# A change to a kernel

A Trainium2 kernel in raw Bass. Each change is traced through the code before it is run; then its result is given, and at the end why.

## The inputs

From the reference program:

~~~python
D_MODEL = 1024
BATCH = 1
SEQ = 512
DEPTH = 1
CHUNK = 64
Q_BLOCK = 128
FOX_HEADS = 8
FOX_HEAD_DIM = 64
FOX_WIDTH = FOX_HEADS * FOX_HEAD_DIM
DIFF_HEADS = 4
DIFF_HEAD_DIM = 64
DIFF_V_DIM = 2 * DIFF_HEAD_DIM
DIFF_WIDTH = DIFF_HEADS * DIFF_V_DIM
N_BRANCH = 2
IN_COLS = 3 * FOX_WIDTH + FOX_HEADS + 3 * DIFF_WIDTH + N_BRANCH * D_MODEL
N_GROUPS = 4
EXPERTS_PER_GROUP = 8
N_EXPERTS = N_GROUPS * EXPERTS_PER_GROUP
TOP_K_EXPERT = 2
D_EXPERT = D_MODEL // 2
MOE_BLOCK = 128
EPS = 1e-6
MIX_WIDTH = D_MODEL
NSA_WIDTH = MIX_WIDTH // 2
NSA_HEAD_DIM = 64
NSA_HEADS = NSA_WIDTH // NSA_HEAD_DIM
NSA_KV_HEADS = 2
NSA_GROUP = NSA_HEADS // NSA_KV_HEADS
NSA_KV_WIDTH = NSA_KV_HEADS * NSA_HEAD_DIM
CMP_STRIDE = 16
CMP_BLOCK = 2 * CMP_STRIDE
CMP_HIDDEN = 4 * NSA_HEAD_DIM
SEL_BLOCK = 64
N_SELECT = 16
WINDOW = 512
FORCED_SCORE = 1.0e4
MLSTM_WIDTH = MIX_WIDTH - NSA_WIDTH
MLSTM_HEADS = 4
MLSTM_V_DIM = MLSTM_WIDTH // MLSTM_HEADS
MLSTM_QK_DIM = MLSTM_V_DIM // 2
def setup_inputs(seed=0):
    out = dict(first_inputs(seed))
    for name, value in second_inputs(seed + 1).items():
        if name != "x":
            out[name + "_2"] = value
    return out
def setup_inputs(seed=0):
    import zlib
    import numpy as np
    out = dict(_drawn_inputs(seed))
    spreads = {}
    factors = {'lam_q1': 8.0,
     'g_subln': 2.99,
     'b_group': 6.534,
     'b_expert': 4.48,
     'g_final': 3.643,
     'cmp_pos_k_2': 64.0,
     'cmp_pos_v_2': 7.589,
     'conv_b_2': 6.98,
     'mlstm_norm_2': 3.799,
     'mix_norm_post_2': 3.595,
     'xattn_norm_pre_2': 4.37,
     'mem_norm_2': 2.757,
     'xattn_norm_post_2': 16.22,
     'ffn_norm_pre_2': 12.398,
     'ffn_norm_post_2': 24.637}
    for name, (base, spread) in spreads.items():
        noise = np.random.default_rng([zlib.crc32(name.encode()), seed]).standard_normal(out[name].shape)
        drawn = base * np.exp(spread * noise) if base else spread * noise
        out[name] = __import__('jax').numpy.asarray(drawn.astype(out[name].dtype))
    for name, factor in factors.items():
        out[name] = (out[name] * factor).astype(out[name].dtype)
    return out
~~~

## The kernel

This version passes the check below. Parts that the changes do not touch are left out, as marked.

~~~python
from contextlib import ExitStack
from itertools import chain
import numpy as np
import concourse.bass as bass
from concourse import mybir
F32 = mybir.dt.float32
FR = mybir.dt.float32r
U32 = mybir.dt.uint32
ALU = mybir.AluOpType
ACT = mybir.ActivationFunctionType
AX = mybir.AxisListType.X
NEG = -1.0e30
EPS = 1e-6
LAM_INIT = 0.8 - 0.6
CAP = 64
# ... lines 16 to 30 left out
CCOL = {"ident": (0, 128), "causal": (128, 256), "ones": (256, 384)}
# ... lines 32 to 81 left out
def build(nc, io):
    with ExitStack() as ctx:
        S = Signals(nc, ctx)
# ... lines 85 to 124 left out
        def thirds(ap, k):
            return ap.rearrange("p (k n) -> p k n", k=k)
        ident, ones = C("ident"), C("ones")
# ... lines 128 to 143 left out
        def scaled_free(nm, t):
            n = len(STAGED.get(nm, (halves, [TQ]))[0])
            return [("turned", nm, t - n, 1)] if t >= n else []
        def gained(nm, t, half):
# ... lines 148 to 163 left out
        def dense(job, name, c0, n, kc=8, k0=0, mode="F", group=None, at=None):
            e = len(entries) if at is None else at
            if mode == "F":
                step = min(n, 2048 // kc // 128 * 128)
                parts = [(slice(0, kc), slice(c, c + step)) for c in range(0, n, step)]
            else:
                step = 2048 // n
                parts = [(slice(k, k + step), slice(0, n)) for k in range(0, kc, step)]
            jobs[job] = [len(pieces) + m for m in range(len(parts))]
            for m, (ks, cs) in enumerate(parts):
                pieces.append((e, ks, cs, m == len(parts) - 1, group))
# ... lines 175 to 194 left out
        after = {n: moe_end + i for i, n in enumerate(("mk0", "nq", "cs", "mk1", "mqk", "ck", "wn", "mv", "cv"))}
# ... lines 196 to 240 left out
        def piece(p):
            e, ks, cs, _, _ = pieces[p]
            kc, n = ks.stop - ks.start, cs.stop - cs.start
# ... lines 244 to 259 left out
        rows = carve(10240, 1024)
        first_squares = carve(9216, 1024)
        frow, ftmp = rows[0:8, 0:512], rows[0:8, 512:1024]
        fz, zr = carve(8192, 1024)[0:8, 0:512], carve(8192, 1024)[0:8, 512:1024]
        diag = C("causal").rearrange("p (o n) -> p o n", o=1).broadcast_to([128, 4, 128])
# ... lines 265 to 315 left out
        XG = [carve(1024 * i, 1024) for i in range(2)]
        YO = halves
        XTF, HCOL = carve(2048, 1024).rearrange("p (k m n) -> p k m n", k=8, m=2), thirds(tq[:, 0:256], 4)
# ... lines 319 to 321 left out
        gain_moe = sb("gain_moe", 8)[:, :]
# ... lines 323 to 353 left out
        def row_of(ap, n, m):
            return ap[:, 0:n].rearrange("p (o n) -> p o n", o=1).broadcast_to([128, m, n])
# ... lines 356 to 399 left out
        r_z = zero_t[0:4, :].broadcast_to([4, 512])
# ... lines 401 to 421 left out
        def program(live):
# ... lines 423 to 426 left out
            def take(*key, hold=False, banks=None):
                banks = banks or pool[0]
                n = turn.get(banks, 0)
                while banks[n % len(banks)] in held:
                    n += 1
                turn[banks] = n + 1
                b = banks[n % len(banks)]
                if holder[b] is not None:
                    for w in pe_at(("free",) + holder[b]):
                        te.wait_ge(*w)
                holder[b], where[key] = key, b
                if hold:
                    held.add(b)
                return PS[b]
            def give(*key):
                held.discard(where[key])
            def bank(*key):
                return PS[where[key]]
# ... lines 445 to 486 left out
            def ve_lead_to(p):
                while led[0] <= p:
                    n = led[0]
                    led[0] += 1
                    e, ks, cs, last, _ = pieces[n]
# ... lines 492 to 494 left out
                    ve.tensor_tensor(lo, loaded(e)[:, ks, cs], hi.bitcast(F32), ALU.subtract).then_inc(
                        *ve_done("weights low", ("low", n), *([("entry used", e)] if last else [])))
            def se_lead_to(p):
                while led[1] <= p:
                    n = led[1]
                    led[1] += 1
                    e, ks, cs, _, _ = pieces[n]
# ... lines 502 to 504 left out
                    se.copy(hi, loaded(e)[:, ks, cs]).then_inc(*se_done("weights high", ("high", n)))
# ... lines 506 to 512 left out
            def beats_F(job, x, kc, n=512, banks=None):
                c = 0
                for p in jobs[job]:
                    hi, lo = piece(p)
                    for m in range(per_piece(job)):
# ... lines 518 to 520 left out
                        ms = slice(128 * m, 128 * m + 128)
# ... lines 522 to 530 left out
            def beats_C(job, x, banks=None):
                for i, p in enumerate(jobs[job]):
                    hi, lo = piece(p)
                    for t in range(4):
# ... lines 535 to 537 left out
                        ts = slice(128 * t, 128 * t + 128)
# ... lines 539 to 577 left out
            def pe_T(job, x, after=(), nt=4, tick=no_tick, early=None, behind=None):
# ... lines 579 to 581 left out
                for i, p in enumerate(names):
# ... lines 583 to 586 left out
                    for t in range(nt):
# ... lines 588 to 590 left out
                        ts = slice(128 * t, 128 * t + 128)
# ... lines 592 to 647 left out
            def pe_norm(nm, what, t, half=0):
                if what == "flip":
# ... lines 650 to 652 left out
                    for k in range(4):
                        kk = 4 * half + k
                        it = te.transpose(ps[:, 128 * k:128 * k + 128], scaled(nm, t)[:, 128 * kk:128 * kk + 128],
                                          ident)
                    it.then_inc(*pe_done("tiles turned", ("turned", nm, t, half)))
            def se_norm(nm, src3, nt, dst, what, t, half=0):
# ... lines 659 to 670 left out
                elif what == "flip":
                    for w in se_at(("gained", nm, t, half)):
                        se.wait_ge(*w)
                    se.copy(dst[0][:, 4 * half:4 * half + 4, 128 * t:128 * t + 128],
                            thirds(gained(nm, t, half), 4)).then_inc(
# ... lines 676 to 691 left out
            def ve_gain(nm, t, half):
                a, _ = PCOL[nm]
                gain = par[:, a + 4 * half:a + 4 * half + 4].rearrange("p (k o) -> p k o", o=1)\
                    .broadcast_to([128, 4, 128])
                for w in ve_at(("turned", nm, t, half), ("par",), *gained_free(nm, t, half)):
                    ve.wait_ge(*w)
                ve.tensor_tensor(thirds(gained(nm, t, half), 4), thirds(bank("norm", nm, t, half)[:, :], 4), gain,
                                 ALU.mult).then_inc(
                    *ve_done("tiles gained", ("gained", nm, t, half), ("free", "norm", nm, t, half)))
            def ve_norm_low(nm, dst, t):
# ... lines 702 to 704 left out
                ve.tensor_tensor(lo, thirds(gained(nm, t, 1), 4), hi.bitcast(F32), ALU.subtract).then_inc(
# ... lines 706 to 733 left out
            def ge_norm(nm, dst, what, t, half=0):
                if what == "flip" and half == 0:
# ... lines 736 to 738 left out
                    ge.tensor_tensor(lo, thirds(gained(nm, t, 0), 4), hi.bitcast(F32), ALU.subtract).then_inc(
                        *ge_done("tokens low by pool", ("normlow", nm, t, 0)))
            def pe_entry(nm, job, x, flips=(), tick=no_tick, stage=None):
                for half in range(2):
                    ts = slice(256 * half, 256 * half + 256)
                    for w in pe_at(*[("normlow", nm, t, h) for t in (2 * half, 2 * half + 1) for h in range(2)]):
                        te.wait_ge(*w)
                    for c in range(len(jobs[job]) * per_piece(job)):
# ... lines 747 to 749 left out
                        ms = slice(128 * m, 128 * m + 128)
# ... lines 751 to 786 left out
            def pe_turn(key, sc, chunks):
# ... lines 788 to 790 left out
                for n, (o, w_) in enumerate(chunks):
                    it = te.transpose(ps[0:w_, 128 * n:128 * n + 128], sc[:, o:o + w_], ident)
                it.then_inc(*pe_done("scores turned", ("turned",) + key))
            def se_turn(key, pt, chunks, freed):
                w_, m = chunks[0][1], 128 * len(chunks)
                for w in se_at(("turned",) + key, *freed):
                    se.wait_ge(*w)
                se.copy(pt[0:w_, 0:m], bank(*key)[0:w_, 0:m]).then_inc(
                    *se_done("turned copies", ("pt",) + key, ("free",) + key))
# ... lines 800 to 820 left out
            def ve_head_table(h, key, roots):
                ve.tensor_tensor(thirds(head_scratch[key][:, 512:1024], 4),
                                 ident.rearrange("p (o n) -> p o n", o=1).broadcast_to([128, 4, 128]),
                                 roots.rearrange("p (k o) -> p k o", o=1).broadcast_to([128, 4, 128]),
                                 ALU.mult).then_inc(*ve_done("head roots", ("headroots", key, h)))
            def ve_head(h, key, what, gain):
# ... lines 827 to 834 left out
                elif what == "times":
                    for w in ve_at(("headspread", key, h)):
                        ve.wait_ge(*w)
                    vstep(ve.scalar_tensor_tensor(o2, bank("head spread", key, h)[:, :], gain, o2, ALU.mult, ALU.mult),
# ... lines 839 to 848 left out
            def pe_row(key, h, row, heads):
                ps = take("row", key, h)
                mm(ps[:, :], ident[0:heads, h:h + 1].broadcast_to([heads, 128]), row, True, True).then_inc(
                    *pe_done("rows", ("row", key, h)))
# ... lines 853 to 857 left out
            def ge_row(key, h, tab):
                for w in ge_at(("rowed", key, h)):
                    ge.wait_ge(*w)
                ge.tensor_tensor(thirds(tab[1], 4), thirds(tab[0], 4), diag, ALU.add).then_inc(
                    *ge_done("masked rows", ("masked", key, h)))
# ... lines 863 to 883 left out
            def split8(key, part=slice(0, 8)):
                return [("lo8", key, c) for c in range(8)[part]]
            def sp_start():
# ... lines 887 to 903 left out
                sp.dma_start(io["vd"].rearrange("h (a e) n -> (h a) e n", e=8),
                             vr.rearrange("p (o n) -> p o n", o=1).broadcast_to([128, 8, 1024])).then_inc(
                    *sp_done("bias rows stored", ("vd",), by=16))
# ... lines 907 to 911 left out
            def ve_start():
# ... lines 913 to 932 left out
                ve.tensor_copy(thirds(rlx, 8), rl.rearrange("p (h o) -> p h o", o=1)
                               .broadcast_to([33, 8, 16])).then_inc(*ve_done("biases repeated", ("rlx",)))
# ... lines 935 to 960 left out
            EARLY = [("rows",), ("forget",), ("forget sum",), ("lambda",)]
            def pe_early(what):
                if what == "rows":
                    for half in range(2):
# ... lines 965 to 967 left out
                        mm(ps[:, :], rlx, oh[:, 512 * half:512 * half + 512], True, True).then_inc(
                            *pe_done("rows", ("vrow", half)))
# ... lines 970 to 983 left out
            def se_early(what):
                if what == "rows":
# ... lines 986 to 998 left out
            def ve_early(what):
                if what == "rows":
# ... lines 1001 to 1049 left out
            def pe_diff():
# ... lines 1051 to 1055 left out
                for part, u in steps(16, 2, 3, True):
# ... lines 1057 to 1061 left out
                    if part == "A":
                        for m in range(2):
                            ps = take("ds", u, m)
                            r = slice(64 * m, 64 * m + 64)
# ... lines 1066 to 1081 left out
            def ve_diff():
# ... lines 1083 to 1085 left out
                for part, u in steps(16, 2, 3, True):
# ... lines 1087 to 1091 left out
                    if part == "B":
                        for m in range(2):
                            sc = SR1[(2 * u + m) % 4]
                            for w in ve_at(("ds", u, m), *([("turned", "dt", u - 2)] if m == 0 and u > 1 else [])):
# ... lines 1096 to 1201 left out
            def pe_fox():
# ... lines 1203 to 1209 left out
                for part, u in steps(16, 2, 3, True):
# ... lines 1211 to 1216 left out
                    if part == "A":
                        for m in range(2):
                            ps = take("fs", u, m)
                            r = slice(64 * m, 64 * m + 64)
# ... lines 1221 to 1244 left out
            def ve_fox():
# ... lines 1246 to 1249 left out
                for part, u in steps(16, 2, 3, True):
# ... lines 1251 to 1257 left out
                    if part == "B":
                        for m in range(2):
# ... lines 1260 to 1263 left out
                            for w in ve_at(("fs", u, m), ("masked", "f", 2 * p + m),
                                           *([("turned", "ft", u - 3, m)] if u > 2 else [])):
# ... lines 1266 to 1330 left out
            def pe_gates():
                pe_F("gb0", H2, 8)
                for half, which in BRANCHES:
                    pe_F(f"p{which}{half}", fox2 if which == "a" else diff2, 4,
                         split8("O", slice(0, 4) if which == "a" else slice(4, 8)))
# ... lines 1336 to 1395 left out
            def pe_turn_x(t, half):
# ... lines 1397 to 1399 left out
                for k in range(4):
                    kk = 4 * half + k
                    it = te.transpose(ps[:, 128 * k:128 * k + 128], X3[:, t, 128 * kk:128 * kk + 128], ident)
                it.then_inc(*pe_done("tiles turned", ("xturned", t, half)))
# ... lines 1404 to 1418 left out
            def pe_wo():
                pe_T("wo0", Y2, early=[split8("y", slice(0, 4)), split8("y", slice(4, 8))])
# ... lines 1421 to 1442 left out
            def ve_wo():
                walk_T(ve_lead, "wo0", lambda t: ve_add_wo(0, t))
                gain = Pm("g_moe").rearrange("p (k o) -> p k o", o=1).broadcast_to([128, 8, 36])
# ... lines 1446 to 1455 left out
                ve.tensor_tensor(thirds(w36p, 8)[:, :, 0:36], thirds(w36, 8), gain, ALU.mult).then_inc(
                    *ve_done("router weights gained", ("w36g",)))
# ... lines 1458 to 1460 left out
            def ge_wo():
                for w in ge_at(*S.ends("gates"), ("logits", 0), ("logits", 1)):
                    ge.wait_ge(*w)
                for i in range(2):
                    ge.memset(XG[i], 0.0).then_inc(*ge_done("gather places cleared", ("cleared", i)))
            def sp_first():
# ... lines 1467 to 1480 left out
                for c in range(8):
                    a, _ = PCOL["g_moe"]
                    src = bass.AP(io["par"].tensor, io["par"].offset + a + c, [[8 * NPAR, 16], [NPAR, 8]])
                    sp.dma_start(gain_moe[16 * c:16 * c + 16, :], src, allow_slow_non_contiguous=True).then_inc(
                        *sp_done("expert gains", ("gain_moe",), by=16))
# ... lines 1486 to 1490 left out
            def pe_logit_tiles(j):
                ps = take("logit tiles", j)
                for w in pe_at(("logit rows", j)):
                    te.wait_ge(*w)
                te.transpose(ps[:, 0:128], logit_rows[:, j, :], ident).then_inc(
                    *pe_done("tiles turned", ("logit tiles", j)))
# ... lines 1497 to 1522 left out
            def se_store_rows(half, t):
                cs = slice(512 * half, 512 * half + 512)
                for w in se_at(("xadd", half, t)):
                    se.wait_ge(*w)
                se.dma_start(hd[128 * t:128 * t + 128, cs], X3[:, t, cs]).then_inc(
                    *se_done(f"rows stored {half} {t}", ("stored", half, t), by=16))
# ... lines 1529 to 1557 left out
            def ve_onehot(dst, src, mx, n, mn):
                io_b = row_of(iotam, n, 4)
                vstep(ve.tensor_tensor(dst, src, mx.broadcast_to([128, 4, n]), ALU.is_equal))
                vstep(ve.tensor_tensor(dst, dst, io_b, ALU.mult))
                vstep(ve.tensor_reduce(mn, dst, AX, ALU.min))
                vstep(ve.tensor_tensor(dst, io_b, mn.broadcast_to([128, 4, n]), ALU.is_equal))
# ... lines 1564 to 1568 left out
            def ve_logit_rows(j):
                for w in ve_at(("logits", j)):
                    ve.wait_ge(*w)
                ve.tensor_copy(logit_rows[:, j, :], bank("logits", j)[:, 0:128]).then_inc(
                    *ve_done("vector copies", ("logit rows", j), ("free", "logits", j)))
# ... lines 1574 to 1581 left out
                          *([("free", "logit tiles", j)] if m else []))
            def ve_router():
# ... lines 1584 to 1616 left out
                vstep(ve.tensor_tensor(O8, row_of(iotam, 32, 8), e8.broadcast_to([128, 8, 32]), ALU.is_equal))
                vstep(ve.tensor_tensor(Cn[:, 0:4, :], O1, O2, ALU.add), ("Cn",))
                for w in range(2):
                    ve.tensor_tensor(B8[:, :, w, :], O8, vals_r[w].broadcast_to([128, 8, 32]), ALU.mult)
                ve.tensor_tensor(gx, L[:, :, 0:4], gm.broadcast_to([128, 4, 4]), ALU.subtract).then_inc(
# ... lines 1622 to 1629 left out
                vstep(ve.tensor_tensor(R8r, row_of(iota, CAP, 8), rk8.broadcast_to([128, 8, CAP]), ALU.is_equal),
                      ("R8",))
                vstep(ve.tensor_copy(cnt, counts[:, 4, :]), ("free", "ranks"))
                of_tile = norm_small["g_moe"][1].rearrange("p (t o) -> p t o", o=1).broadcast_to([128, 4, 32])
# ... lines 1634 to 1657 left out
            def ge_gather(b, x_sem, after):
                for w in ge_at(*after):
                    ge.wait_ge(*w)
                out = XG[b % 2][0:CAP, :] if b >= 32 else XG[b // 2 % 2][CAP * (b % 2):CAP * (b % 2) + CAP, :]
                ge.indirect_dma_start(out=out, out_offset=None, in_=hd,
                                      in_offset=bass.IndirectOffsetOnAxis(ap=places(b, 0), axis=0),
                                      bounds_check=511, oob_is_err=False).then_inc(
                    *ge_done(f"{x_sem}rows in place {b % 2 if b >= 32 else b % 4}", ("rows", b), by=16))
            def x_pe_rows(b, take_, sig):
                for half in range(2):
                    ps = take_("xt", b, half)
                    for w in pe_at(("rows scaled", b)):
                        te.wait_ge(*w)
                    for k in range(4):
                        kk = 4 * half + k
                        it = te.transpose(ps[:, CAP * k:CAP * k + CAP], XG[b % 2][0:CAP, 128 * kk:128 * kk + 128],
                                          ident[0:CAP, 0:CAP])
                    it.then_inc(*pe_done(f"{sig}rows turned", ("xt", b, half)))
            def x_ve_rows(b, sig, after):
                ga = PCOL["g_moe"][0]
                xt = thirds(XT[b % 2][:, 0:8 * CAP], 8)
                for w in ve_at(("rows", b)):
                    ve.wait_ge(*w)
                ve.tensor_scalar(XG[b % 2][0:CAP, :], XG[b % 2][0:CAP, :], rsx[0:CAP, b - 32:b - 31], None,
                                 ALU.mult).then_inc(*ve_done(f"{sig}rows scaled", ("rows scaled", b)))
                for half in range(2):
                    gain = par[:, ga + 4 * half:ga + 4 * half + 4].rearrange("p (k o) -> p k o", o=1)\
                        .broadcast_to([128, 4, CAP])
                    for w in ve_at(("xt", b, half), *after):
                        ve.wait_ge(*w)
                    ve.tensor_tensor(xt[:, 4 * half:4 * half + 4, :], thirds(bank("xt", b, half)[:, 0:4 * CAP], 4),
                                     gain, ALU.mult).then_inc(
                        *ve_done(f"{sig}rows gained", ("xd", b, half), ("free", "xt", b, half)))
            def x_pe_up(b, take_, sig, W, ready, used):
                xt = thirds(XT[b % 2][:, 0:8 * CAP], 8)
                for w in range(2):
                    ps = take_("up", b, w)
                    for s in pe_at(("xd", b, 0), ("xd", b, 1), ready[w]):
                        te.wait_ge(*s)
                    for c in range(4):
                        for k in range(8):
                            it = mm(ps[:, c * CAP:(c + 1) * CAP], W[w][:, k, 128 * c:128 * c + 128], xt[:, k, :],
                                    k == 0, k == 7)
                    it.then_inc(*pe_done(f"{sig}expert products", ("up", b, w), used[w]))
            def x_se_up(b, sig, after):
                m = 4 * CAP
                for w in se_at(("up", b, 0), *after):
                    se.wait_ge(*w)
                se.activation(HID[b % 2][:, 0:m], bank("up", b, 0)[:, 0:m], ACT.Silu).then_inc(
                    *se_done(f"{sig}gates", ("silu", b), ("free", "up", b, 0)))
            def x_ve_up(b, sig, after):
                m = 4 * CAP
                for w in ve_at(("silu", b), ("up", b, 1), *after):
                    ve.wait_ge(*w)
                ve.tensor_tensor(HDT[b % 2][:, 0:m], HID[b % 2][:, 0:m], bank("up", b, 1)[:, 0:m], ALU.mult).then_inc(
                    *ve_done(f"{sig}hidden", ("hid", b), ("free", "up", b, 1)))
            def x_pe_down(b, take_, sig, W, ready, used):
                h = HDT[b % 2]
                for half in range(2):
                    ps = take_("down", b, half)
                    for s in pe_at(("hid", b), ready):
                        te.wait_ge(*s)
                    for k in range(4):
                        it = mm(ps[0:CAP, :], h[:, k * CAP:(k + 1) * CAP], W[:, k, 512 * half:512 * half + 512],
                                k == 0, k == 3)
                    it.then_inc(*pe_done(f"{sig}expert rows", ("down", b, half), *([used] if half else [])))
            def x_se_down(b, sig, after):
                for w in se_at(("down", b, 0), *after):
                    se.wait_ge(*w)
                se.copy(YO[b % 2][0:CAP, 0:512], bank("down", b, 0)[0:CAP, :]).then_inc(
                    *se_done(f"{sig}scalar copies", ("y", b, 0), ("free", "down", b, 0)))
            def x_ve_down(b, sig, after):
                for w in ve_at(("down", b, 1), *after):
                    ve.wait_ge(*w)
                ve.tensor_copy(YO[b % 2][0:CAP, 512:1024], bank("down", b, 1)[0:CAP, :]).then_inc(
                    *ve_done(f"{sig}vector copies", ("y", b, 1), ("free", "down", b, 1)))
            def ge_scatter(b, sig):
                for w in ge_at(("y", b, 0), ("y", b, 1)):
                    ge.wait_ge(*w)
                ge.indirect_dma_start(out=yd, out_offset=bass.IndirectOffsetOnAxis(ap=places(b, 1), axis=0),
                                      in_=YO[b % 2][0:CAP, :], in_offset=None, bounds_check=1023,
                                      oob_is_err=False).then_inc(
# ... lines 1740 to 1745 stand in the diff
                    for w in pe_at(("rows", 2 * m), ("rows", 2 * m + 1)):
                        te.wait_ge(*w)
                    for k in range(4 * half, 4 * half + 4):
                        it = te.transpose(ps[:, 128 * (k % 4):128 * (k % 4) + 128], XG[m % 2][:, k:1024:8], ident)
                    it.then_inc(*pe_done("rows turned", ("ert", m, half)))
            def ve_rows(m):
                for half in range(2):
                    ks = slice(4 * half, 4 * half + 4)
                    gain = gain_moe[:, ks].rearrange("p (k o) -> p k o", o=1).broadcast_to([128, 4, 2 * CAP])
                    for w in ve_at(("ert", m, half), ("gain_moe",), *([("up", 2 * m - 1, 1)] if m else [])):
                        ve.wait_ge(*w)
                    ve.tensor_tensor(XTF[:, ks, :, :].rearrange("p k m n -> p k (m n)"),
                                     thirds(bank("ert", m, half)[:, :], 4), gain, ALU.mult).then_inc(
                        *ve_done("rows gained", ("xgain", m, half), ("free", "ert", m, half)))
            def pe_up(b):
                for w in range(2):
                    e = entry_of(b, w)
                    W = thirds(loaded(e), 8)
                    ps = take("up", b, w)
# ... lines 1765 to 1771 stand in the diff
                                    W[:, k, 256 * half:256 * half + 256], k == 0, k == 7)
                    it.then_inc(*pe_done("expert products", ("up", b, w), ("entry used", e)))
            def se_hidden(b):
                for w in se_at(("up", b, 0), ("rsc",), *([("hid", b - 1)] if b else [])):
                    se.wait_ge(*w)
                se.activation(GATE, bank("up", b, 0)[:, 0:256], ACT.Silu, scale=rsc[:, b:b + 1]).then_inc(
                    *se_done("gates", ("silu", b), ("free", "up", b, 0)))
            def ve_hidden(b):
                for w in ve_at(("silu", b), ("up", b, 1), *([("hturn", b - 1)] if b else [])):
                    ve.wait_ge(*w)
                ve.scalar_tensor_tensor(HROW, bank("up", b, 1)[:, 0:256], rsc[:, b:b + 1], GATE, ALU.mult,
                                        ALU.mult).then_inc(
                    *ve_done("hidden", ("hid", b), ("free", "up", b, 1)))
            def pe_turn_hidden(b):
                ps = take("hturn", b)
                for s in pe_at(("hid", b)):
                    te.wait_ge(*s)
                for k in range(4):
                    for half in range(2):
                        a = CAP * half
                        it = mm(ps[a:a + CAP, CAP * k:CAP * k + CAP], HROW[a:a + CAP, k:256:4],
                                ident[a:a + CAP, a:a + CAP], True, True)
                it.then_inc(*pe_done("hidden turned", ("hturn", b)))
            def se_turned(b):
                for w in se_at(("hturn", b), *([("down", b - 1)] if b else [])):
                    se.wait_ge(*w)
                se.copy(HCOL, thirds(bank("hturn", b)[:, 0:4 * CAP], 4)).then_inc(
                    *se_done("hidden columns", ("hcol", b), ("free", "hturn", b)))
            def pe_down(b):
                e = entry_of(b, 2)
                W = thirds(loaded(e), 4)
                ps = take("down", b)
                for s in pe_at(("hcol", b), ("load", e)):
                    te.wait_ge(*s)
                for k in range(4):
                    for half in range(2):
                        it = mm(ps[CAP * half:CAP * half + CAP, :], HCOL[:, k, :],
                                W[:, k, 512 * half:512 * half + 512], k == 0, k == 3)
                it.then_inc(*pe_done("expert products", ("down", b), ("entry used", e)))
            def se_down(b):
                for w in se_at(("down", b), *([("out", b - 2)] if b > 1 else [])):
                    se.wait_ge(*w)
                se.copy(YO[b % 2][0:CAP, 0:512], bank("down", b)[0:CAP, :]).then_inc(
                    *se_done("scalar copies", ("y", b, 0), ("free", "down", b)))
            def ve_down(b):
                for w in ve_at(("down", b), *([("out", b - 2)] if b > 1 else [])):
                    ve.wait_ge(*w)
# ... lines 1819 to 1825 stand in the diff
                    if b < 31 and b % 2:
                        pe_rows((b + 1) // 2)
                    if b:
                        pe_down(b - 1)
                    if b < 32:
                        pe_turn_hidden(b)
                    if b == 23:
                        ps = take("extra idx")
                        for w in pe_at(("BX",)):
                            te.wait_ge(*w)
                        for n in range(8):
                            mm(ps[0:CAP, 0:2 * NEX], R8r[:, n, :], BX[:, n, :, :], n == 0, n == 7)
                        ps = take("extra roots")
                        for n in range(8):
                            it = mm(ps[0:CAP, 0:NEX], R8[:, n, :], q8[:, n, 0:NEX], n == 0, n == 7)
                        it.then_inc(*pe_done("ranks", ("extra sum",)))
                    if b == 29:
                        pe_memory()
                S.close("pe", "experts")
            def pe_memory():
                for t in range(2):
                    for half in range(2):
                        ps = take("norm", "mem", t, half)
                        for w in pe_at(("normed", "mem", t)):
                            te.wait_ge(*w)
                        for k in range(4):
                            kk = 4 * half + k
                            it = te.transpose(ps[:, 128 * k:128 * k + 128], memt[:, t, 128 * kk:128 * kk + 128], ident)
                        it.then_inc(*pe_done("tiles turned", ("turned", "mem", t, half)))
            def se_memory():
                ssq, rstd = norm_small["mem"]
                for w in se_at(("memt",), ("eps",)):
                    se.wait_ge(*w)
                se.activation(mem_squares[:, 0, :], memt[:, 0, :], ACT.Square, accum_out=ssq[:, 0:1])
                sstep(se.activation(mem_squares[:, 1, :], memt[:, 1, :], ACT.Square, accum_out=ssq[:, 1:2]))
                se.activation(rstd[:, 0:2], ssq[:, 0:2], ACT.Sqrt, bias=eps_t, scale=1.0 / 1024.0).then_inc(
                    *se_done("roots", ("root", "mem")))
            def ve_memory_scale():
                _, rstd = norm_small["mem"]
                for w in ve_at(("root", "mem")):
                    ve.wait_ge(*w)
                vstep(ve.reciprocal(rstd[:, 0:2], rstd[:, 0:2]))
                for t in range(2):
                    ve.tensor_scalar(memt[:, t, :], memt[:, t, :], rstd[:, t:t + 1], None, ALU.mult).then_inc(
                        *ve_done("tiles scaled", ("normed", "mem", t)))
            def ve_memory_gain():
                for t in range(2):
                    for half in range(2):
                        a = PCOL["mem"][0] + 4 * half
                        gain = par[:, a:a + 4].rearrange("p (k o) -> p k o", o=1).broadcast_to([128, 4, 128])
                        for w in ve_at(("turned", "mem", t, half)):
                            ve.wait_ge(*w)
                        ve.tensor_tensor(memT[:, 4 * half:4 * half + 4, 128 * t:128 * t + 128],
                                         thirds(bank("norm", "mem", t, half)[:, :], 4), gain, ALU.mult).then_inc(
# ... lines 1880 to 1886 stand in the diff
                    if b < 31 and b % 2:
                        ve_rows((b + 1) // 2)
                    if b:
                        ve_down(b - 1)
                    if 2 <= b < 22 or b == 24:
                        go(places_, 1)
                    if b == 28:
                        ve_memory_scale()
                    elif b == 30:
                        ve_memory_gain()
                S.close("ve", "experts")
            def se_experts():
                for b in range(33):
                    if b < 32:
                        se_hidden(b)
                    if b:
                        se_down(b - 1)
                    if b < 32:
                        se_turned(b)
                    if b == 27:
                        se_memory()
                S.close("se", "experts")
            def ge_experts():
                for w in ge_at(("idx",), *STORED, ("cleared", 0), ("cleared", 1)):
                    ge.wait_ge(*w)
                for b in range(4):
                    ge_gather(b, "", [])
                for b in range(33):
                    if b < 28:
                        ge_gather(b + 4, "", [("ert", b // 2, 0), ("ert", b // 2, 1)])
                    if b:
                        ge_scatter(b - 1, "")
            def sp_experts():
                for b in range(32):
                    sp_used(entry_of(b, 0), entry_of(b, 1))
                    if b:
                        sp_used(entry_of(b - 1, 2))
                    if b == 25:
                        for w in sp_at(("extra idx",)):
                            sp.wait_ge(*w)
                        sp.dma_start(memt, io["mem"].rearrange("(t p) n -> p t n", p=128)).then_inc(
                            *sp_done("memory", ("memt",), by=16))
                sp_used(entry_of(31, 2))
            def ve_extra_places():
                vstep(ve.tensor_scalar(ex, cnt, CAP + 0.5, None, ALU.is_ge))
                for m in range(2, NLIM + 1):
                    vstep(ve.tensor_scalar(t32, cnt, CAP * m + 0.5, None, ALU.is_ge))
                    vstep(ve.tensor_tensor(ex, ex, t32, ALU.add))
                yield True
                vstep(ve.memset(t32, 0.0))
                vstep(ve.tensor_tensor_scan(cin, ex, t32, 0.0, ALU.add, ALU.add))
                vstep(ve.tensor_tensor(exs, cin, ex, ALU.subtract))
                for j in range(NEX):
                    vstep(ve.tensor_scalar(t32, cin, j + 0.5, None, ALU.is_lt))
                    vstep(ve.tensor_reduce(eid[:, j:j + 1], t32, AX, ALU.add))
                    yield True
                vstep(ve.tensor_scalar(eid[:, 0:NEX], eid[:, 0:NEX], 31.0, None, ALU.min))
                vstep(ve.tensor_copy(eid[:, NEX:NEX + 1], cin[:, 31:32]))
                vstep(ve.tensor_copy(eidu[:, :], eid))
                yield True
                exb = exs.rearrange("p (o n) -> p o n", o=1).broadcast_to([128, 8, 32])
                vstep(ve.tensor_tensor(q8, O8, exb, ALU.mult))
                vstep(ve.tensor_reduce(xs8, q8, AX, ALU.add))
                vstep(ve.tensor_scalar(bb8, rk8, CAP - 0.5, None, ALU.is_ge))
                vstep(ve.tensor_copy(tb8, bb8))
                yield True
                for m in range(2, NLIM + 1):
                    vstep(ve.tensor_scalar(t8, rk8, CAP * m - 0.5, None, ALU.is_ge))
                    vstep(ve.tensor_tensor(bb8, bb8, t8, ALU.add))
                yield True
                vstep(ve.tensor_scalar(rr8, bb8, -float(CAP), None, ALU.mult))
                vstep(ve.tensor_tensor(rr8, rr8, rk8, ALU.add))
                vstep(ve.tensor_tensor(bb8, bb8, xs8, ALU.add))
                vstep(ve.tensor_tensor(bb8, bb8, tb8, ALU.mult))
                vstep(ve.tensor_scalar(bb8, bb8, -1.0, None, ALU.add))
                for w in ve_at(("idx sum",)):
                    ve.wait_ge(*w)
                vstep(ve.tensor_tensor(R8r, row_of(iota, CAP, 8), rr8.broadcast_to([128, 8, CAP]), ALU.is_equal))
                vstep(ve.tensor_tensor(OX, row_of(iota, NEX, 8), bb8.broadcast_to([128, 8, NEX]), ALU.is_equal))
                of_tile = norm_small["g_moe"][1].rearrange("p (t o) -> p t o", o=1).broadcast_to([128, 4, NEX])
                for w in range(2):
                    ve.tensor_tensor(q8[:, 4 * w:4 * w + 4, 0:NEX], OX[:, 4 * w:4 * w + 4, :], of_tile, ALU.mult)
                ve.tensor_tensor(BX[:, :, 0, :], OX, vals_r[0].broadcast_to([128, 8, NEX]), ALU.mult)
                vstep(ve.tensor_tensor(BX[:, :, 1, :], OX, vals_r[1].broadcast_to([128, 8, NEX]), ALU.mult), ("BX",))
# ... lines 1971 to 1973 left out
                vstep(ve.tensor_copy(rsx[0:CAP, :], bank("extra roots")[0:CAP, 0:NEX]), ("free", "extra roots"))
# ... lines 1975 to 2020 left out
            def ge_extra():
                def body(b):
                    ge_gather(b, "x ", [("xt", b - 2, 1)] if b > 33 else [])
                    ge_scatter(b, "x ")
                    if b == NBLK - 1:
                        for w in ge_at(("out", b - 1), ("out", b)):
                            ge.wait_ge(*w)
                        ge.memset(XG[0][0:1, 0:1], 0.0).then_inc(*ge_done("x rows all out", ("xall",)))
# ... lines 2029 to 2043 left out
            def sp_combine():
                for w in sp_at(*S.ends("experts"), *ROWS_OUT):
                    sp.wait_ge(*w)
                for t in range(4):
                    sp.dma_start(G2[t], yd[256 * t:256 * t + 256, :].rearrange("(p k) n -> p (k n)", k=2)).then_inc(
                        *sp_done(f"expert rows back {t}", ("ldy", t), by=16))
                    if t == 1:
                        sp.dma_start(gfin, io["g_final"].partition_broadcast(128)).then_inc(
                            *sp_done("final gain", ("gfin",), by=16))
# ... lines 2053 to 2170 left out
            def pe_keys(c, p, m, used):
                hi, lo = piece(p)
                ms = slice(128 * m, 128 * m + 128)
# ... lines 2174 to 2179 left out
            def pe_values():
                for t in range(4):
                    ts = slice(128 * t, 128 * t + 128)
# ... lines 2183 to 2218 left out
            def se_wall():
                for w in se_at(("wgt",), ("wif",), ("turned", "mix_pre", 3, 1), ("normlow", "mix_pre", 3, 0),
# ... lines 2221 to 2225 left out
            def ve_wall():
                none = zero_t.rearrange("p (a o) -> p a o", a=1)
                for w in ve_at(("turned", "mix_pre", 3, 1), ("normlow", "mix_pre", 3, 0)):
                    ve.wait_ge(*w)
                for wall in walls:
                    for (_, a), (b, _) in zip(WALL, WALL[1:]):
                        ve.tensor_copy(wall[:, :, a:b], none.broadcast_to([128, 8, b - a]))
# ... lines 2233 to 2273 left out
            def pe_project_nsa():
# ... lines 2275 to 2306 left out
                for t in range(4):
                    it = te.transpose(ps[:, 24 * (3 - t):24 * (3 - t) + 24], gsig[:, 128 * t:128 * t + 128], ident[0:24, 0:24])
                it.then_inc(*pe_done("scores turned", ("gat",)))
# ... lines 2310 to 2312 left out
                for n in range(2):
                    for t in range(4):
                        it = te.transpose(ps[:, 16 * n + 4 * t:16 * n + 4 * t + 4],
                                          (r_c, r_d)[n][:, 128 * t:128 * t + 128], ident[0:4, 0:4])
                it.then_inc(*pe_done("scores turned", ("mcol",)))
                S.close("pe", "nsa in")
            def ve_project_nsa():
# ... lines 2320 to 2323 left out
                def windows(kv):
                    pa0 = PCOL[("pos_k", "pos_v")[kv]][0]
                    pos = par[:, pa0:pa0 + 16].rearrange("p (j o) -> p j o", o=1).broadcast_to([128, 16, 31])
# ... lines 2327 to 2428 left out
            def head_rows(k):
                return slice(64 * k, 64 * k + 64)
# ... lines 2431 to 2441 left out
            def pe_nsa():
# ... lines 2443 to 2446 left out
                for part, u in nsa_steps(("A", "C", "beat", "E")):
# ... lines 2448 to 2464 left out
                    elif part == "C":
                        sc = nsa_scores(u)
                        for n, turns in enumerate(nsa_turns(u)):
# ... lines 2468 to 2470 left out
                            for m, (k, o) in enumerate(turns):
                                it = te.transpose(ps[:, 128 * m:128 * m + 128], sc[k][:, o:o + 128], ident)
                            it.then_inc(*pe_done("scores turned", ("turned", "nt", u, n)))
# ... lines 2474 to 2497 left out
            def ve_compressed(u, part):
# ... lines 2499 to 2501 left out
                def of_groups(a):
                    return a.rearrange("p (k o) -> p k o", o=1).broadcast_to([128, 8, 31])
# ... lines 2504 to 2526 left out
            def ve_nsa():
# ... lines 2528 to 2533 left out
                for part, u in nsa_steps(("B", "N", "beat", "E")):
# ... lines 2535 to 2539 left out
                    if part == "B":
                        for w in ve_at(("ns", u), *([("U", p)] if br == 0 else []),
                                       *([("turned", "nt", u - 4, len(nsa_turns(u - 4)) - 1)] if u > 3 else [])):
# ... lines 2543 to 2576 left out
            def se_nsa():
# ... lines 2578 to 2580 left out
                for part, u in nsa_steps(("C", "B", "beat", "E")):
# ... lines 2582 to 2597 left out
                    elif part == "C":
                        at = 0
                        for n, turns in enumerate(nsa_turns(u)):
                            m = 128 * len(turns)
                            for w in se_at(("turned", "nt", u, n), *([("mixed", "nt", u - 2)] if u > 1 else [])):
                                se.wait_ge(*w)
                            se.copy(NPT[u % 2][:, at:at + m], bank("nt", u, n)[:, 0:m]).then_inc(
                                *se_done("turned copies", ("pt", "nt", u, n), ("free", "nt", u, n)))
# ... lines 2606 to 2636 left out
            def pe_ml():
# ... lines 2638 to 2640 left out
                for part, u in steps(16, 3, 4):
# ... lines 2642 to 2648 left out
                    r = slice(64 * (h % 2), 64 * (h % 2) + 64)
# ... lines 2650 to 2686 left out
            def se_ml():
# ... lines 2688 to 2690 left out
                for part, u in steps(16, 3, 4):
# ... lines 2692 to 2701 left out
                    elif part == "B":
                        for w in se_at(("masked", "m", h), *([("turned", "mt", u - 5)] if u > 4 else [])):
# ... lines 2704 to 2770 left out
            def sp_gain(nm, after):
                for w in sp_at(*after):
                    sp.wait_ge(*w)
                sp.dma_start(gpost, io[nm].partition_broadcast(128)).then_inc(
                    *sp_done("row gains", ("gain", nm), by=16))
            def pe_post(job, key, tick):
                early = [split8(key, slice(0, 4)), split8(key, slice(4, 8))]
                for half in range(2):
                    pe_T(f"{job}{half}", H2, tick=tick, early=early if half == 0 else [(), ()])
            def ve_rows_gain(job, nm, half, t):
                c = slice(512 * half, 512 * half + 512)
                for w in ve_at(("psq", nm, 4 * half + t), ("gain", nm)):
                    ve.wait_ge(*w)
                ve.tensor_tensor(ypost[:, t, c], bank(f"{job}{half}", t)[:, :], gpost[:, c], ALU.mult).then_inc(
                    *ve_done("rows times gains", ("y", nm, half, t), ("free", f"{job}{half}", t)))
# ... lines 2786 to 2849 left out
            LAST_TURNS = (slice(0, 3), slice(3, 4), slice(4, 6), slice(6, 8))
# ... lines 2851 to 2918 left out
            def ve_cross():
                def gain(t):
# ... lines 2921 to 2923 left out
                gain(0)
                gain(1)
# ... lines 2926 to 2930 left out
                gain(2)
                ve_lead_to(jobs["xkv2"][1])
                gain(3)
# ... lines 2934 to 3058 left out
            def se_xa():
# ... lines 3060 to 3062 left out
                for part, u in steps(16, 3, 4):
# ... lines 3064 to 3075 left out
                    if part == "B":
                        for w in se_at(("max", "xs", u), *([("turned", "xt", u - 5)] if u > 4 else [])):
# ... lines 3078 to 3098 left out
            def ve_xo():
# ... lines 3100 to 3108 left out
                def gain(t):
# ... lines 3110 to 3112 left out
                gain(0)
                gain(1)
# ... lines 3115 to 3119 left out
                gain(2)
# ... lines 3121 to 3124 left out
                gain(3)
# ... lines 3126 to 3183 left out
            def sp_ffn():
                for w in sp_at(*S.ends("ffn in")):
                    sp.wait_ge(*w)
                sp.dma_start(gffn, io["ffn_post"].partition_broadcast(128)).then_inc(
                    *sp_done("feed-forward gains", ("gain", "ffn_post"), by=16))
# ... lines 3189 to 3200 left out
            def pe_ffn():
# ... lines 3202 to 3209 left out
                for c in range(6):
                    ah, al = split_a(c)
                    for m, p in enumerate(jobs[f"fd{c}"]):
# ... lines 3213 to 3215 left out
                        for t in range(4):
                            ts = slice(128 * t, 128 * t + 128)
                            for half in range(2):
                                hs = slice(512 * half, 512 * half + 512)
# ... lines 3220 to 3226 left out
            def ve_ffn():
# ... lines 3228 to 3241 left out
                for t in range(4):
                    for half in range(2):
                        hs = slice(512 * half, 512 * half + 512)
                        for w in ve_at(("psq", "ffn_post", 4 * half + t), ("gain", "ffn_post")):
                            ve.wait_ge(*w)
                        ve.tensor_tensor(yffn[:, t, hs], bank("ffn", t, half)[:, :], gffn[:, hs], ALU.mult).then_inc(
                            *ve_done("rows times gains", ("y", "ffn_post", t, half)))
# ... lines 3249 to 3381 left out
        S.table, S.live = S.fresh, True
# ... lines 3383 to 3427 left out
def host_arrays(inp):
    g = {k: np.asarray(v) for k, v in inp.items()}
    con, rcon, sel, db, bucket = constants()
    def rows(a):
# ... lines 3432 to 3436 left out
    par = np.concatenate([
        cols(g["g_mix"]), cols(g["b_gate"]), cols(g["g_subln"]), cols(g["g_moe"]), cols(g["mix_norm_pre_2"]),
        cols(g["xattn_norm_pre_2"]), cols(g["mem_norm_2"]), cols(g["ffn_norm_pre_2"]), cols(g["mlstm_norm_2"]),
        cols(g["conv_b_2"]), cw, cols(g["cmp_pos_k_2"]), cols(g["cmp_pos_v_2"]), rows(g["b_fgate"]), rows(gb2[0]),
        rows(gb2[1])], 1)
# ... lines 3442 to 3475 left out
~~~

## The check

Each version is built for the chip and then run in the instruction-level simulator with its race detector on. The run must end, and the outputs must be finite and agree with the reference within bounds. A version can fail by a data race, a semaphore race, a deadlock, NaN or inf, wrong values, a read of memory that it has not written, or a refusal by the build. The simulator fills memory that was never written with NaN and refuses most reads of bytes that still belong to an earlier tile.

## Change 1, to the kernel above

~~~diff
--- before.py
+++ after.py
@@ -1740,6 +1740,28 @@
                     *ge_done(f"{sig}rows out {b % 2}", ("out", b), by=16))
             def entry_of(b, w):
                 return jobs[("w1", "w3", "w2")[w]][b]
+            def pe_first_rows():
+                for e in range(2):
+                    a = CAP * e
+                    for half in range(2):
+                        ps = bank("ert", 0, half) if e else take("ert", 0, half)
+                        for w in pe_at(("rows", e)):
+                            te.wait_ge(*w)
+                        for k in range(4 * half, 4 * half + 4):
+                            c = 128 * (k % 4) + a
+                            it = te.transpose(ps[:, c:c + CAP], XG[0][a:a + CAP, k:1024:8], ident[a:a + CAP, a:a + CAP])
+                        it.then_inc(*pe_done("rows turned", ("ert", 0, half, e), *([("ert", 0, half)] if e else [])))
+            def ve_first_rows():
+                for e in range(2):
+                    for half in range(2):
+                        ks = slice(4 * half, 4 * half + 4)
+                        gain = gain_moe[:, ks].rearrange("p (k o) -> p k o", o=1).broadcast_to([128, 4, CAP])
+                        for w in ve_at(("ert", 0, half, e), ("gain_moe",)):
+                            ve.wait_ge(*w)
+                        ve.tensor_tensor(XTF[:, ks, e, :], thirds(bank("ert", 0, half)[:, :], 4)[:, :, CAP * e:CAP * e + CAP],
+                                         gain, ALU.mult).then_inc(
+                            *ve_done("rows gained", ("xgain", e, half, "first"),
+                                     *([("xgain", 0, half), ("free", "ert", 0, half)] if e else [])))
             def pe_rows(m):
                 for half in range(2):
                     ps = take("ert", m, half)
@@ -1765,7 +1787,7 @@
                     for s in pe_at(("load", e)):
                         te.wait_ge(*s)
                     for k in range(8):
-                        for s in pe_at(("xgain", b // 2, k // 4)):
+                        for s in pe_at(("xgain", b // 2, k // 4) if b else ("xgain", 0, k // 4, "first")):
                             te.wait_ge(*s)
                         for half in range(2):
                             it = mm(ps[CAP * half:CAP * half + CAP, 0:256], XTF[:, k, b % 2, :],
@@ -1819,7 +1841,7 @@
                 ve.tensor_copy(YO[b % 2][0:CAP, 512:1024], bank("down", b)[CAP:2 * CAP, :]).then_inc(
                     *ve_done("vector copies", ("y", b, 1), ("free", "down", b)))
             def pe_experts():
-                pe_rows(0)
+                pe_first_rows()
                 for b in range(33):
                     if b < 32:
                         pe_up(b)
@@ -1880,7 +1902,7 @@
                             *ve_done("tiles gained", ("memory", t, half), ("free", "norm", "mem", t, half)))
             def ve_experts():
                 places_ = ve_extra_places()
-                ve_rows(0)
+                ve_first_rows()
                 for b in range(33):
                     if b < 32:
                         ve_hidden(b)
~~~

### Trace

1. The diff, hunk by hunk.
- Hunk 1 adds `pe_first_rows`: 64-row transposes of `XG[0]` into the two PSUM banks `("ert", 0, 0)` and `("ert", 0, 1)`, with signals `("ert", 0, half, e)` plus `("ert", 0, half)` when `e` is 1.
- Hunk 1 also adds `ve_first_rows`: four multiplies from those banks into `XTF[:, ks, e, :]`, with signals `("xgain", e, half, "first")` plus, at `e` = 1, `("xgain", 0, half)` and the bank's free key.
- Hunk 2: `pe_up(0)` waits on `("xgain", 0, k // 4, "first")` instead of `("xgain", 0, k // 4)`.
- Hunk 3: `pe_experts` calls `pe_first_rows()` in place of `pe_rows(0)`.
- Hunk 4: `ve_experts` calls `ve_first_rows()` in place of `ve_rows(0)`.

2. Shapes of the new transposes, with CAP = 64. For `e` = 0, `a` = 0, the input `XG[0][0:64, k:1024:8]` is 64 partitions by 128 columns, the identity is `ident[0:64, 0:64]`, and the output `ps[:, c:c + CAP]` is 128 partitions by 64 columns. At k = 0, 1, 2, 3 the column starts are 0, 128, 256, 384. For `e` = 1 the input and identity start at partition 64, and the columns start at 64, 192, 320, 448. The last ends at 512, so each output lies within one 2 KiB bank. The identity block at rows and columns 64 to 127 is itself an identity, and input and identity share a start partition. The final contents equal those of the full 128-row transpose: column `128*(k%4) + 64*e + n`. The arithmetic is right.

3. Sources of the transposes. `ge_gather` for b = 0 writes `XG[0][0:64]` and for b = 1 writes `XG[0][64:128]`, from `XG[b // 2 % 2][CAP * (b % 2):...]`. PE waits on `("rows", 0)` before the first half and `("rows", 1)` before the second. The two gathers use different signal names, `rows in place 0` and `rows in place 1`, so neither count fills the other. `ge_experts` waits on `("cleared", 0)` and `("cleared", 1)` first, so the zero fill precedes the gathers. Every byte read has a writer.

4. Does a later gather overwrite `XG[0]` too early? Gather 4 has `4 // 2 % 2 = 0`, so it writes `XG[0][0:64]`; it is issued at b = 0 after `("ert", 0, 0)` and `("ert", 0, 1)`. Those keys are now attached to the `e` = 1 increments, the later ones on the same PE signal. The Trainium skill says that matmuls complete in program order, so both `e` parts have read `XG[0]` by then. Gather 5 waits on the same pair. Closed.

5. The DVE operands. `thirds(bank(...), 4)[:, :, 64*e:64*e + 64]` is [128, 4, 64] in PSUM, `gain` is [128, 4, 64] broadcast from SBUF, and the output `XTF[:, ks, e, :]` is [128, 4, 64]. One tensor input is in PSUM, which VectorE allows. The gains are waited for through `("gain_moe",)`.

6. The consumer in `pe_up`. For b = 0, k = 0 to 3 waits on `("xgain", 0, 0, "first")` and k = 4 to 7 on `("xgain", 0, 1, "first")`; the reads are `XTF[:, k, 0, :]`, written by DVE at `e` = 0. For b = 1 the keys are `("xgain", 0, 0)` and `("xgain", 0, 1)`, raised with the `e` = 1 writes of `XTF[:, ks, 1, :]`. DVE's `e` = 1 write may run while PE reads the m = 0 columns, but those bytes are disjoint: column `k*128 + n` against `k*128 + 64 + n`. For b = 2 the key is `("xgain", 1, half)` from `ve_rows(1)`; the new four-part key `("xgain", 1, half, "first")` is a different name. Closed.

7. Could it deadlock? PE needs rows 0 and 1, both gathered before any wait on PE in `ge_experts`. DVE's first part needs PE's first part, and its second needs PE's second. `pe_up(0)` follows on PE and needs only DVE's first part. No cycle appears. The `free` key comes with `e` = 1, after the last read of the bank, so a later `take` that lands on it waits long enough.

8. Now the banks while both engines are at work. `ps = bank("ert", 0, half) if e else take("ert", 0, half)` returns the same bank for both `e`. The schedule of PE is:
- `e` = 0, half 0: four transposes into bank P, then `("ert", 0, 0, 0)`;
- `e` = 0, half 1: four into bank Q, then `("ert", 0, 1, 0)`;
- wait on `("rows", 1)`;
- `e` = 1, half 0: four into bank P at columns 64, 192, 320, 448;
- `e` = 1, half 1: four into bank Q.

DVE, after `("ert", 0, 0, 0)`, reads bank P at columns 0 to 63, 128 to 191, 256 to 319 and 384 to 447, then does the same in Q after `("ert", 0, 1, 0)`.

Question: is DVE's first read of P ordered against PE's second write of P? The only wait before the PE write is `for w in pe_at(("rows", e))`, which names a gather. Gather 1 depends on nothing DVE does with `ert`. `bank(...)` contains no wait; only `take` waits on `("free",) + holder[b]`, and it is not called again. In the other direction, DVE waits only for its own part's key. So the two are unordered.

9. Do disjoint columns rescue it? The ranges differ, but P is one 2 KiB bank and both accesses span all 128 partitions, hence the same four quadrants. The Trainium skill's PSUM page states that a TensorE write and a VectorE read on one bank and quadrant collide even at disjoint columns, that the hardware does not arbitrate, and that PSUM is to be guarded by bank and quadrant. The previous `pe_rows(0)` finished every transpose of a bank before signalling `("ert", 0, half)`, so its reader never shared the bank with a writer. That protection went with the replaced call.

10. How likely is the overlap? Gathers 0 to 3 are issued back to back, so rows 1 can already be there when PE reaches `e` = 1. PE then enters P after only the four transposes into Q, about when DVE is reading P. For Q the gap is again four transposes, while DVE handles P and then Q. If rows 1 were late the accesses would miss each other in time, but no wait enforces that.

11. A second point on the same banks: the transposes of `e` = 0 use row tiles at 0 and those of `e` = 1 row tiles at 64, in one bank. The PSUM page warns that different row tiles may not write one bank at once. Four transposes into the other bank stand between. The written-bits do no harm: a transpose that clears bits leaves the earlier columns' data in place, and nothing accumulates.

12. Weighing. Values, keys, slot reuse and progress all come out right. One definite fault is that PE writes banks `("ert", 0, 0)` and `("ert", 0, 1)` for `e` = 1 with no order against DVE's reads of the same banks for `e` = 0. The forecast is a data race in the form of a PSUM bank conflict, met early in the expert stage. The residual doubt is whether the detector looks at whole banks rather than bytes; the check's list of failures names a bank conflict.

Verdict before the run: it fails with a data race (chance of passing: 10 in 100).

### Result

The version failed with a data race.

~~~text
PsumBankConflict: PSUM bank conflict (core 0): PE WRITE(ps7) and the earlier DVE READ(ps7) both use PSUM bank 7, partitions 0-31, and nothing orders them: the earlier instruction is DVE instruction #556 and engine PE is only synchronized with DVE instructions through #548.
Prior Instruction I-11581 : DVE TensorTensor wait:S[expert_gains]>=128 out=[dt.float32@arenaf_set+6144:[[16448, 128], [128, 4], [1, 64]]] in=[dt.float32@ps7_set:[[512, 128], [128, 4], [1, 64]], dt.float32@gain_moe_set:[[8, 128], [1, 4], [0, 64]]] op=AluOpType.mult  update:S[rows_gained]++1
Current Instruction I-2503 :  PE Matmult wait:S[rows_in_place_1]>=16 out=[dt.float32@ps7_set+64:[[512, 128], [1, 64]]] in=[dt.float32@con_set+24640:[[384, 64], [1, 64]], dt.float32@arenaf_set+1056768:[[16448, 64], [8, 128]]] start_tensor_calc=True stop_tensor_calc=True is_transpose=True tile_size=(64, 128) tile_position=(64, 0) 
~~~

## Trying a fix

Step 8 found it: DVE #556 reads ps7 from column 0 for `e` = 0, half 0; PE's transpose writes ps7 at column 64 for `e` = 1, waiting only on S[rows_in_place_1]>=16. PE is synchronized with DVE only through #548, so this wait must add DVE's read.

~~~diff
--- before.py
+++ after.py
@@ -1746,5 +1746,5 @@
                     for half in range(2):
                         ps = bank("ert", 0, half) if e else take("ert", 0, half)
-                        for w in pe_at(("rows", e)):
+                        for w in pe_at(("rows", e), *([("xgain", 0, half, "first")] if e else [])):
                             te.wait_ge(*w)
                         for k in range(4 * half, 4 * half + 4):
~~~

Each `e` = 1 write now waits for DVE's read of that same bank, for both halves. DVE's read itself waits for PE's `e` = 0 transposes, so the two row tiles are ordered too. No cycle arises: DVE's first two multiplies need only `e` = 0 work and the gains. The remaining risk is a hidden fault in the interleaved `XTF` accesses, whose columns are disjoint by the arithmetic; it weighs little. Chance of passing: 88 in 100.

The patched version passed the check.

The run confirms that the added wait ends the conflict; the patched version was not run on a chip. It cures the fault: PE's `e` = 1 transposes into each bank follow DVE's `e` = 0 read. That overlap within one bank is given up; between the two banks it stays possible. The try's "this wait must add DVE's read" is too strong, since a separate bank, or `take` with its own free key, would also serve.

## Why change 1 failed

The deciding rule, stated by the message and by the Trainium skill's PSUM page, goes by bank and quadrant, so disjoint columns do not separate a reader from a writer. In the original kernel `pe_rows(0)` wrote all rows before signalling, so no reader shared the bank with a writer. On a chip, by that page, overlapping accesses raise `PSUM_COLLISION` and mostly corrupt the read; whether they overlap here was not run.

The trace in hindsight. The forecast was right, and step 8 decided it, with step 9 supplying the rule. One statement in step 12 is false: the check's list of failures names a data race but no bank conflict. The forecast does not rest on it.

The result settles the doubt in step 12: the checker works by bank and quadrant, since it objects to byte ranges that do not meet.

Step 10's timing is a guess; the message shows missing order, not a measured overlap. Step 11's row-tile point went unreported. In the patched version PE's `e` = 1 transposes wait for a DVE read that itself waited for the `e` = 0 transposes of that bank, so the two row tiles are ordered there as well.

To carry over. When a fill of one PSUM bank is split so that its reader can start on the first part, check that the later TensorE writes wait for that read, or go to another bank or to quadrants that the read does not touch; disjoint columns in one bank and quadrant are not enough.
